# A change to a kernel

A Trainium2 kernel in raw Bass. Each change is traced through the code before it is run; then its result is given, and at the end why.

## The inputs

From the reference program:

~~~python
D_MODEL = 1024
BATCH = 1
SEQ = 1024
DEPTH = 1
DEC_BATCH = 8
DEC_SEQ = 1
PAST_LEN = 8192
PAGE_SIZE = 128
MIX_WIDTH = D_MODEL
SSM_WIDTH = MIX_WIDTH // 2
CONV_WIDTH = MIX_WIDTH - SSM_WIDTH
SSM_GROUP = 16
N_SSM_GROUPS = SSM_WIDTH // SSM_GROUP
SSM_STATE = 64
CONV_K = 3
CONV_HEADS = 8
D_FF = 2816
IN_PROJ_WIDTH = SSM_WIDTH + 3 * CONV_WIDTH
EPS = 1e-6
DT_MIN = 1e-3
DT_MAX = 1e-1
kernel_name = "hymba_s5_shortconv_macaron_step"
~~~

The reference program's inputs, by name, type and shape:

~~~text
x_prompt: float32 [1, 1024, 1024]
x_sample: float32 [8, 1, 1024]
state_ssm_re: float32 [1, 8, 32, 64]
state_ssm_im: float32 [1, 8, 32, 64]
state_conv: float32 [1, 8, 2, 512]
ffn1_norm: float32 [1, 1024]
ffn1_w_gate: float32 [1, 1024, 2816]
ffn1_w_up: float32 [1, 1024, 2816]
ffn1_w_down: float32 [1, 2816, 1024]
mix_norm: float32 [1, 1024]
w_in: float32 [1, 1024, 2048]
ssm_lambda_re: float32 [1, 32, 64]
ssm_lambda_im: float32 [1, 32, 64]
ssm_log_dt: float32 [1, 32]
ssm_b_re: float32 [1, 32, 64, 16]
ssm_b_im: float32 [1, 32, 64, 16]
ssm_c_re: float32 [1, 32, 16, 64]
ssm_c_im: float32 [1, 32, 16, 64]
ssm_d: float32 [1, 512]
ssm_w_glu: float32 [1, 512, 512]
ssm_b_glu: float32 [1, 512]
conv_w: float32 [1, 3, 512]
w_out: float32 [1, 1024, 1024]
ffn2_norm: float32 [1, 1024]
ffn2_w_gate: float32 [1, 1024, 2816]
ffn2_w_up: float32 [1, 1024, 2816]
ffn2_w_down: float32 [1, 2816, 1024]
final_norm: float32 [1024]
~~~

## The kernel

This version passes the check below. Parts that the changes do not touch are left out, as marked.

~~~python
from contextlib import ExitStack
import numpy as np
import concourse.bass as bass
from concourse import mybir
F32 = mybir.dt.float32
F32R = mybir.dt.float32r
ALU = mybir.AluOpType
ACT = mybir.ActivationFunctionType
P = 128
D = 1024
DC = D // P
SEQ = 1024
DEC = 8
S8 = 8
NK = SEQ // S8
NT = SEQ + DEC
TB = 3
TW = NT // TB
QW = TW // 4
NPAIR = TB * DC // 2
# ... lines 21 to 23 left out
FO = 4
W = 512
WC = W // P
G = 32
GP = G // 2
C16 = 16
NS = 64
EPS = 1e-6
UC = DEC + NK + DEC
XC = DEC + 1 + NK + DEC
YC = DEC + NK
# ... lines 35 to 41 left out
        self.slot, self.before = slot, before
    def full(self, bank):
        return 3 * self.before + bank + 1
    def at(self, step):
        return Unit(self.slot, self.before + step)
def plan():
    units, used, weights, loaded = {}, [0, 0], {}, [0, 0, 0]
    def weigh(name, slot, times=1):
        weights[name] = (slot, loaded[slot])
        loaded[slot] += times
    def add(name, slot, weighted=False, times=1, weights_in=None):
# ... lines 53 to 60 left out
    for j, slot in enumerate((1, 0, 2, 1)):
# ... lines 62 to 69 left out
    for c in range(WC):
        for what in ("xc", "gc", "gb"):
# ... lines 72 to 78 left out
    add("states", 0)
# ... lines 80 to 83 left out
UNITS, WEIGHTS = plan()
# ... lines 85 to 88 left out
for _c in range(WC):
    WEIGHTED += [("xc", _c), ("gc", _c), ("gb", _c)]
WEIGHTED += [("glu", j) for j in range(WC)]
DOWN1, DOWNC, DOWNS = 0, FO, FO + WC
TILES = TB * DC
# ... lines 94 to 117 left out
PLAIN_ORDER = [(n + i, half) for n in (0, 2, 4) for half in range(2) for i in range(2)]
BLOCKS = [(0, 0), (0, 1), (1, 2), (0, 2), (1, 1), (1, 0)]
UP_PLAIN = [(0, 2, "v"), (0, 0, "x"), (0, 1, "y"), (1, 2, "v"), (1, 0, "x"), (1, 1, "y")]
UP_ORDER = [(n, half) for n in range(6) for half in range(2)]
# ... lines 122 to 150 left out
def slot_free(t, slot):
# ... lines 152 to 154 left out
    steps = [products_before(e) + len(PLAIN_ORDER) * g + i + 1 for g in range(n) for i, (m, half) in enumerate(PLAINS[g][1])
             if slot_of(g, 2 * PLAINS[g][0][m][0] + half) == slot]
# ... lines 157 to 194 left out
TILE_AFTER = [5 + 38 * n // TILES for n in range(TILES)]
ORDINARY_AFTER = [3 + 34 * n // TILES for n in range(TILES)]
def hybrid_trunk(nc, a, o):
    ctx = ExitStack()
    def sb(name, shape, dt=F32, stack=ctx):
        return stack.enter_context(nc.sbuf_tensor(name, shape, dt))
    def sem(name):
        return ctx.enter_context(nc.semaphore(name))
    def dram(name, shape):
        return nc.dram_tensor(name, shape, F32, kind="Internal").ap()
    with ctx:
        HT = sb("HT", [P, DC, NT])
        st = ExitStack()
# ... lines 208 to 216 left out
        XRX = sb("XRX", [P, 3, 4, TW], F32, st)
        DQH2 = sb("DQH2", [P, 512], F32R, st)
        st.close()
        RAW = sb("RAW", [P, 3, D])
        WH = sb("WH", [P, 3, D], F32R)
        WL = sb("WL", [P, 3, D], F32R)
        IDENT = sb("IDENT", [P, P])
        ONES = sb("ONES", [P, P])
        S = sb("S", [P, NT])
        T = sb("T", [P, NT])
        GAIN = sb("GAIN", [P, 3, DC])
        EPSC = sb("EPSC", [P, 1])
        CW = sb("CW", [P, 3, WC])
        BG = sb("BG", [P, WC])
        CBT = sb("CBT", [P, WC, 2 * DEC])
        VOUT = sb("VOUT", [P, WC, 16])
        SS = sb("SS", [P, S8 + 1, 2])
        RS = sb("RS", [P, S8 + 1])
        RQ = sb("RQ", [QW, 2 * TB, 4])
        LRI = sb("LRI", [P, 3, GP])
        TMP = sb("TMP", [P, 14, GP])
        AP8 = sb("AP8", [P, S8, 3, GP])
        DT = sb("DT", [32, GP])
        DM = sb("DM", [32, C16])
        st = ExitStack()
        XD = sb("XD", [DEC, D], F32, st)
        JUNK = sb("JUNK", [P, D], F32, st)
# ... lines 244 to 250 stand in the diff
        HR = sb("HR", [P, 2, NT], F32, st)
# ... lines 252 to 257 stand in the diff
        CARR = sb("CARR", [P, 2, P], F32, st)
        CBUF = sb("CBUF", [16, W], F32, st)
        st.close()
        DQH1 = sb("DQH1", [P, 512], F32R, st)
        st2 = ExitStack()
        DQL1 = sb("DQL1", [P, 512], F32R, st2)
        st2.close()
        DQR1 = sb("DQR1", [P, 512], F32, st)
        st.close()
        R = sb("R", [P, NT])
        V = R
        st = ExitStack()
        BRAW = sb("BRAW", [P, 2, GP, C16], F32, st)
        PAR = sb("PAR", [96, P], F32, st)
        st.close()
        CS = sb("CS", [P, 2, P], F32, st)
        st.close()
        ST1 = sb("ST1", [P, 2, GP, GP], F32, st)
        ST2 = sb("ST2", [P, 2, GP, GP], F32, st)
        st.close()
        AST = [sb(f"AST{n}", [P, 512], F32, st) for n in range(2)]
# ... lines 279 to 284 stand in the diff
        st.close()
        ZH = sb("ZH", [P, WC, NT], F32R, st)
        ZL = sb("ZL", [P, WC, NT], F32R, st)
        st.close()
        sb("over_XH", [P, DC, NT], F32, st)
        LATE = []
        for n in range(DC):
            sb(f"over_XL{n}", [P, 2 * TW], F32, st)
            LATE.append(sb(f"LATE{n}", [P, TW], F32, st))
        st.close()
        st2 = ExitStack()
        sb("over_XHM", [P, 6, 4, TW], F32, st2)
        WOH, WOL, WOR = [None] * 3, [None] * 3, [None] * 3
        for n in range(3):
            WOH[n] = sb(f"WO{n}_hi", [P, D], F32R, st2)
            nest = ExitStack()
            WOL[n] = sb(f"WO{n}_lo", [P, D], F32R, nest)
            nest.close()
            WOR[n] = sb(f"WO{n}_raw", [P, D], F32, st2)
            if n == 0:
                sb("over_B23", [P, 8 * TW - 2 * D], F32, st2)
        st2.close()
        XHM = sb("XHM", [P, 6, 4, TW], F32R, st)
        st2 = ExitStack()
        XLM = sb("XLM", [P, 6, 4, TW], F32R, st2)
        st2.close()
        XRM = sb("XRM", [P, 6, 4, TW], F32, st)
        st.close()
        XH = sb("XH", [P, DC, NT], F32R)
        XL = sb("XL", [P, DC, NT], F32R)
        st = ExitStack()
        X = sb("X", [P, S8, D], F32, st)
        st.close()
        CA = sb("CA", [P, GP, 2, 9 * C16], F32, st)
        BD = sb("BD", [P, GP, 2, 2 * C16], F32, st)
# ... lines 320 to 324 left out
        sb("over_CA", [P, GP, 2, 9 * C16], F32, st)
        sb("over_BD", [P, GP, 2, 2 * C16], F32, st)
        KT = sb("KT", [32, GP, 15 * C16], F32, st)
        DTM = sb("DTM", [32, GP, C16], F32, st)
        st.close()
        U = sb("U", [P, G, UC], F32, st)
        XS = sb("XS", [P, 2 * GP, XC], F32, st)
# ... lines 332 to 334 left out
        ZT = sb("ZT", [P, WC, NT], F32, st)
# ... lines 336 to 346 left out
        def unit_slot(k):
            UH[k] = sb(f"U{k}_hi", [P, 512], F32R, st)
            UL[k], UR[k] = low(f"U{k}")
# ... lines 350 to 396 left out
        AB = [[BANKS[0][:, 0:512], BANKS[0][:, 512:1024], BANKS[2][:, 0:512]],
              [BANKS[1][:, 0:512], BANKS[1][:, 512:1024], BANKS[2][:, 512:1024]]]
        DB = [ctx.enter_context(nc.psum_tensor(f"bank_down{b}", [P, 512], F32)) for b in range(2)]
        UD = dram("u_scratch", [W, NT])
        ZD = dram("z_scratch", [W, NT])
        CAD = dram("ca_scratch", [P, GP * 2, 9 * C16])
        BSD = dram("bs_scratch", [P, GP, 2, P])
        BDD = dram("bd_scratch", [P, GP, 2, 2 * C16])
        T0D = dram("t0_scratch", [P, GP, 2, P])
        banks_full = [sem("banks_full_0"), sem("banks_full_1")]
        banks_free = [sem("banks_free_0"), sem("banks_free_1")]
# ... lines 408 to 412 left out
        down_full = sem("down_full")
        down_free = sem("down_free")
# ... lines 415 to 428 left out
        acc_done = sem("acc_done")
# ... lines 430 to 448 left out
        pool_step = sem("pool_step")
        ca_out = sem("ca_out")
# ... lines 451 to 454 left out
        t0_out = sem("t0_out")
# ... lines 456 to 461 left out
        scanned = sem("scanned")
        conv_step = sem("conv_step")
        conv_in = sem("conv_in")
        cb_zero = sem("cb_zero")
        y_tab = [sem(f"y_tab_{j}") for j in range(WC)]
# ... lines 467 to 490 left out
        h_raw = sem("h_raw")
        h_high = sem("h_high")
        h_split = sem("h_split")
        dq_in = [sem(f"dq_in_{n}") for n in range(5)]
        dq_hi = sem("dq_hi")
        dq_ready = sem("dq_ready")
        pair_full = sem("pair_full")
        pair_free = sem("pair_free")
        out_full = sem("out_full")
        block = ctx.enter_context(nc.Block())
        def cols(tb):
            return slice(tb * TW, (tb + 1) * TW)
        def norm_square(k, i):
            if i % 6 < 3:
                return SQ[:, (i % 6) * TW:(i % 6 + 1) * TW]
            return LATE[4 + i % 3][:, :] if k == 1 else S[:, cols(i % 3)]
        BANK = [{"x": AB[g][0], "y": AB[g][1], "v": AB[g][2]} for g in range(2)]
        def block_cols(e, tb):
            return cols(TB - 1 - tb) if e == 0 else cols(tb)
        def gated(e, block):
            return (S, T)[block[0]][:, block_cols(e, block[1])]
        def hidden(e, block):
            return HR[:, block[0], block_cols(e, block[1])]
        def h_block(p, n):
            return gated(ffn_of(p), UP_BLOCKS[n]) if p in PAIR0 else hidden(ffn_of(p), BLOCKS[n])
        def pair_of(k, m):
            return LATE[m % 4][:, :] if k == 1 else T[:, cols(m % 3)]
        def ring(i):
# ... lines 519 to 525 stand in the diff
        alone_order = [0, 1, 2, 3] * 5 + [0, 1, 0, 1]
        def down_bank(d, t):
            if not (isinstance(d, int) and d in alone):
                return DB[t % 2], TILES * d + t - 1
            n = alone_order[t]
            if n in alone_order[:t]:
                last = max(i for i in range(t) if alone_order[i] == n)
                return (DB[n] if n < 2 else alone[d][n - 2][0]), TILES * d + last + 1
            return (DB[n], TILES * d + t - 1) if n < 2 else alone[d][n - 2]
        def x_bank(s):
            if s < 6:
                return AB[1][1 + s % 2], s - 2 if s >= 2 else None
            return AB[1][2], s - 1
        def low_count(k, i):
            return xn_low, XN * k + i + 1
        def wait_xn(eng, k):
            eng.wait_ge(*low_count(k, XN - 1))
        def take(eng, unit, bank=0):
            if isinstance(unit.before, int) and 3 * unit.before + bank == 0:
                return
            eng.wait_ge(banks_free[unit.slot], 3 * unit.before + bank)
        def last_tile(d):
            return TILES * (d + 1)
        x_rows = a["x_prompt"].rearrange("b (k s) d -> (b k) s d", s=S8)
        xs_rows = a["x_sample"].rearrange("b t d -> (b t) d")
        w_in = a["w_in"][0]
        def columns(w, n, k=DC):
            return w.rearrange("(c p) m -> p c m", p=P)[:, 0:k, n * P:(n + 1) * P] if isinstance(n, int) \
                else w.rearrange("(c p) m -> p c m", p=P)[:, 0:k, bass.ds(n * P, P)]
        def weights_of(name):
# ... lines 556 to 558 left out
            first = {"u": 0, "xc": W, "gb": 2 * W, "gc": 3 * W}[what] // P
# ... lines 560 to 563 left out
        def _(sp):
# ... lines 565 to 646 left out
            sp.wait_ge(ca_out, 16)
# ... lines 648 to 655 left out
            sp.wait_ge(pair_full, TILES * PAIRS[0])
            sp.dma_start(BS[:, :, :, :], BSD).then_inc(tables_in, 16)
            sp.dma_start(BD[:, :, :, :], BDD).then_inc(tables_in, 16)
            sp.dma_start(CA[:, :, :, :].rearrange("p g r n -> p (g r) n"), CAD).then_inc(tables_in, 16)
            load(2, DOWNC, down_rows(a["w_out"][0], WC))
            wait_xn(sp, 1)
            for ri, name in enumerate(("state_ssm_re", "state_ssm_im")):
                sp.dma_start(CARR[:, ri, :], a[name][0].rearrange("b (g e) p -> (b g) (e p)", e=2)).then_inc(carr_in, 16)
            sp.dma_start(CBUF[:, :], a["state_conv"][0].rearrange("b r c -> (b r) c")).then_inc(carr_in, 16)
            def store_u(j):
                unit = UNITS[("u", j)]
                sp.wait_ge(banks_free[unit.slot], unit.full(2))
                sp.dma_start(UD[j * P:(j + 1) * P, :], (S, T)[j % 2][:, :]).then_inc(u_out[j], 16)
            store_u(0)
            load_named(("xc", 0))
            store_u(1)
            load_named(("gc", 0))
            store_u(2)
            load_named(("gb", 0))
            store_u(3)
            for j in range(WC):
                sp.wait_ge(u_out[j], 16)
            sp.wait_ge(u_zero, 1)
            ug = UD.rearrange("(g c) n -> c g n", c=C16)
            for s in range(S8):
                sp.dma_start(U[s * C16:(s + 1) * C16, :, DEC:DEC + NK], ug[:, :, s * NK:(s + 1) * NK]).then_inc(u_in, 16)
            with nc.allow_non_contiguous_dma(reason="32 bytes a row, small"):
                sp.dma_start(U[0:C16, :, 0:DEC], ug[:, :, SEQ:NT]).then_inc(u_in, 16)
                sp.dma_start(U[P - C16:P, :, DEC + NK:UC], ug[:, :, SEQ:NT]).then_inc(u_in, 16)
            sp.wait_ge(dt_k, 1)
            for s in range(S8):
                for g2 in range(2):
                    sp.dma_start(T0D[s * C16:(s + 1) * C16, :, g2, :],
                                 KT[g2 * C16:(g2 + 1) * C16, :, (7 - s) * C16:(7 - s) * C16 + P]).then_inc(t0_out, 16)
            for c in range(1, WC):
                for what in ("xc", "gc", "gb"):
                    load_named((what, c))
# ... lines 693 to 705 stand in the diff
                                 CAD[half, 8 * j:8 * j + 8, C16:]).then_inc(y_tab[j], 16)
            def load_z(j):
                sp.wait_ge(z_out[j], 16 * 9)
                sp.dma_start(ZT[:, j, :], ZD[j * P:(j + 1) * P, :]).then_inc(zt_in[j], 16)
            for j in range(WC):
                if j == WC - 1:
                    states = UNITS["states"]
                    sp.wait_ge(banks_full[states.slot], states.full(2))
                    load_z(0)
                    load_z(1)
                unit = UNITS[("y", j)]
                sp.wait_ge(banks_free[unit.slot], unit.full(2))
                zg = ZD[j * P:(j + 1) * P, :].rearrange("(g c) n -> c g n", c=C16)
                for t in range(S8):
                    sp.dma_start(zg[:, :, t * NK:(t + 1) * NK],
                                 Z[t * C16:(t + 1) * C16, j % 2, :, DEC:YC]).then_inc(z_out[j], 16)
                with nc.allow_non_contiguous_dma(reason="32 bytes a row, small"):
                    sp.dma_start(zg[:, :, SEQ:NT], Z[0:C16, j % 2, :, 0:DEC]).then_inc(z_out[j], 16)
            load_z(2)
            load_z(3)
            load(2, DOWNS, down_rows(a["w_out"][0], 0))
            for n in range(3):
                sp.dma_start(WOR[n][:, :], down_rows(a["w_out"][0], n + 1)).then_inc(wo_in[n], 16)
            sp.wait_ge(st_out, 2)
            for ri, (ps, ss) in enumerate((("re_prompt", "re_sample"), ("im_prompt", "im_sample"))):
                sp.dma_start(o[ps][0, 0].rearrange("(g e) p -> g (e p)", e=2), STO[0:GP, 2 + ri, :]).then_inc(small_out, 16)
                sp.dma_start(o[ss][0].rearrange("b (g e) p -> (b g) (e p)", e=2), STO[:, ri, :]).then_inc(small_out, 16)
# ... lines 733 to 742 left out
            sp.wait_ge(sums_done, 2 * NPAIR)
# ... lines 744 to 759 left out
        def _(pe):
# ... lines 761 to 768 left out
            def down_tile(d, par, tb, j):
# ... lines 770 to 775 left out
                else:
                    pe.wait_ge(down_free, free)
                out = out[:, 0:TW]
                m = slice(j * P, (j + 1) * P)
                product3(out, WH[:, slot, m], WL[:, slot, m], HH[:, par, cols(tb)], HL[:, par, cols(tb)], True, True
                         ).then_inc(down_full, 1)
            def down_start(d):
                slot, n = down_weights(d)
                pe.wait_ge(w_split[slot], n + 1)
            def down_block(d, par, tb):
                pe.wait_ge(h_ready, 3 * d + tb + 1)
                for j in range(DC):
                    down_tile(d, par, tb, j)
            def project(unit, weight, xh=XH, xl=XL, k=DC, x_wait=None, down=None):
                slot, number = weight
                pe.wait_ge(w_split[slot], number + 1)
                if down is not None:
                    down_start(down[0])
                for tb in range(TB):
# ... lines 795 to 800 left out
                    for c in range(k):
                        m = slice(c * P, (c + 1) * P)
# ... lines 803 to 808 left out
            def project_two(units, weights, k, after):
                for tb in range(TB):
                    for unit in units:
                        bank_wait(unit, tb)
                    for group in (((0, 1),) if k > 0 and tb < TB - 1 else ((0,), (1,))):
# ... lines 814 to 817 left out
                        for c in range(DC):
                            m = slice(c * P, (c + 1) * P)
# ... lines 820 to 829 left out
            def norm_sums(free, k, pairs):
                for m in pairs:
# ... lines 832 to 834 left out
                    pe.wait_ge(acc_done, NPAIR * (k - 1) + m + 1)
# ... lines 836 to 857 left out
            def keep_clock(bank, times):
                for n in range(times):
                    pe.transpose(bank[:, (n % 4) * P:(n % 4 + 1) * P], IDENT[:, :], IDENT[:, :])
            def x_transpose(s):
                pe.wait_ge(x_in[s], 16)
                for h in range(2):
                    if s > 0:
                        pe.wait_ge(xt_free[h], s)
                    for c in range(4 * h, 4 * h + 4):
                        m = slice(c * P, (c + 1) * P)
                        if s < S8:
                            last = pe.transpose(DB[h][:, (c % 4) * P:(c % 4 + 1) * P], X[:, s, m], IDENT[:, :])
                        else:
                            last = pe.transpose(DB[h][:, (c % 4) * DEC:(c % 4 + 1) * DEC], XD[:, m], IDENT[0:DEC, 0:DEC])
# ... lines 872 to 885 left out
            def parameters():
# ... lines 887 to 889 left out
                pe.transpose(DB[0][:, 0:96], PAR[:, :], IDENT[0:96, 0:96]).then_inc(par_full, 1)
                pe.wait_ge(c_in, 64)
                for ri in range(2):
                    if ri == 1:
                        pe.wait_ge(par_free, 1)
                    for q in range(4):
                        last = pe.transpose(DB[1 - ri][:, q * P:(q + 1) * P], CL[:, ri, q, :], IDENT[:, :])
                    last.then_inc(par_full, 1)
            keep_clock(AB[0][0], 20)
# ... lines 899 to 906 left out
            def pair_tile(p, n):
# ... lines 908 to 911 left out
                at = TILES * p + n
                if at >= 2:
                    pe.wait_ge(pair_free, at - 1)
                else:
                    pe.wait_ge(down_free, TILES * (DOWN1 + FO))
                hi, lo, _ = quarter(4 * p + q)
                out = DB[at % 2][:, 0:TW]
                rows = block_cols(ffn_of(p), tb)
                for x in range(2):
                    m = slice(256 * x + (j % 2) * P, 256 * x + (j % 2 + 1) * P)
# ... lines 922 to 948 left out
            def ffn_passes(e):
                for g in range(2):
# ... lines 951 to 953 left out
                    if e == 0 and g == 0:
                        down_start(DOWN1 + FO - 1)
                    for i, (n, half) in enumerate(PLAINS[g][1]):
                        f, tb, bank = PLAINS[g][0][n]
                        k, u = slot_of(t, 2 * f + half), PLAIN_X[tb][half]
                        pe.wait_ge(unit_ready[k], ready_count(t))
                        if half == 0 and n >= 3:
                            pe.wait_ge((silu_done, h_raw)[g], len(PLAIN) * PAIR0[e] + n - 2)
                        for c in range(4):
                            if e == 1 and g == 0:
                                pe.wait_ge(xu_ready[u], c + 1 + (u == T2))
                            m = slice(c * P, (c + 1) * P)
                            last = product3(BANK[g][bank][:, 0:TW], UH[k][:, m], UL[k][:, m], xh(e, u)[:, c], xl(e, u)[:, c],
                                            half == 0 and c == 0, half == 1 and c == 3)
                            if c == 3:
                                last.then_inc(products, 1)
                            if e == 0 and g == 0:
                                for n2 in range(TILES):
# ... lines 972 to 977 left out
                for t in range(FIRST[e] + 2, LAST_PASS[e] + 1):
                    p, g = divmod(t, 2)
                    for i, name in enumerate(ORDER):
# ... lines 981 to 985 left out
                        for c in range(4):
                            m = slice(c * P, (c + 1) * P)
# ... lines 988 to 991 left out
                            if g == 0:
                                for n in range(TILES):
# ... lines 994 to 1001 left out
            for n in range(TILES):
# ... lines 1003 to 1010 left out
            keep_clock(AB[0][0], 12)
            norm_sums(None, 1, (10, 11))
            keep_clock(AB[0][0], 8)
            project_two((UNITS[("u", 0)], UNITS[("u", 1)]), (WEIGHTS[("u", 0)], WEIGHTS[("u", 1)]), 1,
                        {(0, 1, 4): lambda: norm_spread(1, 2)})
            pe.wait_ge(pair_free, TILES * PAIRS[0])
# ... lines 1017 to 1034 left out
                                         start=ri == 0, stop=ri == 1)
                last.then_inc(banks_full[unit.slot], 1)
            unit = UNITS["carried"]
            pe.wait_ge(carr_in, 48)
            bank_wait(unit, 2)
            for ri in range(2):
                last = pe.transpose(AB[unit.slot][0][:, ri * P:(ri + 1) * P], CARR[:, ri, :], IDENT[:, :])
            last.then_inc(banks_full[unit.slot], 3)
            unit = UNITS["buffer"]
            bank_wait(unit, 2)
            for j in range(WC):
                last = pe.transpose(AB[unit.slot][0][:, j * 16:(j + 1) * 16], CBUF[:, j * P:(j + 1) * P],
                                    IDENT[0:16, 0:16])
            last.then_inc(banks_full[unit.slot], 3)
            for c in range(WC):
                project(UNITS[("xc", c)], WEIGHTS[("xc", c)])
                project(UNITS[("gc", c)], WEIGHTS[("gc", c)], down=None if c == 0 else (DOWNC + c - 1, (c - 1) % 2))
                project(UNITS[("gb", c)], WEIGHTS[("gb", c)])
                if c == 0:
                    keep_clock(DB[0], 60)
                    pe.wait_ge(u_in, 16 * 10)
                    for n, items in enumerate(V_BANKS):
                        unit, b = UNITS[("v", n // 3)], n % 3
                        bank_wait(unit, b)
                        for q, i in enumerate(items):
                            ri, g = divmod(i, GP)
                            for g2 in range(2):
                                half = slice(g2 * NS, (g2 + 1) * NS)
# ... lines 1063 to 1086 stand in the diff
            for ri in range(2):
                pe.transpose(AB[unit.slot][0][:, ri * P:(ri + 1) * P], DNEW[:, ri, :], IDENT[:, :])
                last = pe.transpose(AB[unit.slot][0][0:GP, (2 + ri) * P:(3 + ri) * P],
                                    XS[:, ri * GP:(ri + 1) * GP, DEC + NK], IDENT[:, :])
            last.then_inc(banks_full[unit.slot], 3)
            unit = UNITS["vout"]
            bank_wait(unit, 2)
            pe.wait_ge(conv_in, 4 * WC)
# ... lines 1095 to 1101 stand in the diff
                if n == 0:
                    pe.wait_ge(w_split[2], DOWNS + 1)
                pe.wait_ge(wo_ready, 2 * n + 1)
                pe.wait_ge(h_ready, 3 * (DOWNS + 2 * n + 1) + tb + 1)
                out, free = down_bank(d, DC * tb + m)
                if isinstance(free, Unit):
                    pe.wait_ge(banks_free[free.slot], free.full(2))
                else:
                    pe.wait_ge(down_free, free)
                block = slice(m * P, (m + 1) * P)
                pairs = [(WH[:, 2, block], WL[:, 2, block])] if n == 0 else []
                pairs += [(WOH[i][:, block], WOL[i][:, block]) for i in ((0,), (1, 2))[n]]
                for x, (hi, lo) in enumerate(pairs):
                    last = product3(out[:, 0:TW], hi, lo, HH[:, x, cols(tb)], HL[:, x, cols(tb)], x == 0, x == 1)
# ... lines 1116 to 1122 stand in the diff
                    for tb in range(TB):
                        for m in range(DC):
                            out_tile2(0, tb, m)
                    pe.wait_ge(down_free, TILES * DOWNS + 20)
                project(UNITS[("glu", j)], WEIGHTS[("glu", j)], ZH, ZL, WC, x_wait=zw if j == 0 else None)
            for tb in range(TB):
                for m in range(DC):
                    out_tile2(1, tb, m)
                    if (tb, m) in SUMS_AT:
                        norm_sums(UNITS[("glu", 3)], 2, (2 * SUMS_AT.index((tb, m)), 2 * SUMS_AT.index((tb, m)) + 1))
                    if (tb, m) in ((1, 5), (2, 7)):
                        norm_spread(2, tb - 1)
            pe.wait_ge(down_free, TILES * (DOWNS + 2))
            pe.wait_ge(banks_free[0], UNITS[("glu", 2)].full(2))
            pe.wait_ge(banks_free[1], UNITS[("glu", 3)].full(2))
            keep_clock(AB[0][0], 12)
            norm_sums(UNITS[("glu", 3)], 2, (10, 11))
            keep_clock(AB[0][0], 8)
            ffn_passes(1)
            p = LAST_PAIR[1]
            def out_tile(n):
                s = OUT_ORDER[n]
                if n == 0:
                    banks_of_ffn(1)
                if n >= 3:
                    pe.wait_ge(out_done, n - 2)
                pe.wait_ge(pair_free, TILES * p + DC * (n // 3 + 1))
                m = NK if s < S8 else DEC
# ... lines 1151 to 1154 left out
            for n in range(TILES):
# ... lines 1156 to 1163 left out
        def _(act):
            def split_hi(slot, n, k=DC, unit=None, down=None):
# ... lines 1166 to 1168 left out
                if down is not None:
                    act.wait_ge(down_full, last_tile(down))
                act.activation(WH[:, slot, 0:k * P], RAW[:, slot, 0:k * P], ACT.Copy).then_inc(w_hi[slot], 1)
            def h_hi(d, par, tb, wait, reuse=True):
                act.wait_ge(*wait)
                if reuse and not (isinstance(d, int) and d < 2):
                    act.wait_ge(down_full, TILES * (d - 1))
# ... lines 1176 to 1204 left out
            def norm(k, d, free_unit):
                def squares(tb, first, last):
                    for c in range(first, last):
                        i = DC * tb + c
                        if k == 1:
                            act.wait_ge(pair_free, TILES * LAST_PAIR[0] + DC * tb + c + 1)
                        else:
                            act.wait_ge(down_free, TILES * d + DC * tb + c + 1)
                        if i >= 6:
                            act.wait_ge(acc_done, NPAIR * (k - 1) + (i - 6) // 2 + 1)
                        act.activation(norm_square(k, i), HT[:, c, cols(tb)], ACT.Square).then_inc(sq_done, 1)
                def root(tb):
                    n = TB * (k - 1) + tb
                    act.wait_ge(sums_done, NPAIR * (k - 1) + DC // 2 * (tb + 1))
# ... lines 1219 to 1268 left out
            def ffn(which, down):
                ug, uu = UNITS["gate" + which], UNITS["up" + which]
                wg, wu = GATE[which], UP[which]
                def silu(f, blocks=range(TB)):
                    for tb in blocks:
# ... lines 1274 to 1279 left out
                        act.activation(S[:, cols(tb)], AB[0][tb][:, 0:TW], ACT.Silu).then_inc(banks_free[0], 1)
# ... lines 1281 to 1327 left out
            def x_spread(s):
                m = P if s < S8 else DEC
                spread(s, slice(s * P, s * P + m), x_bank(s)[0][:, 0:m])
            def x_copy(s):
                for h in range(2):
                    act.wait_ge(xt_full, 2 * s + h + 1)
                    act.activation(HT[:, 4 * h:4 * h + 4, s * P:s * P + P],
                                   DB[h][:, 0:4 * P].rearrange("p (c n) -> p c n", n=P), ACT.Copy).then_inc(xt_free[h], 1)
# ... lines 1336 to 1406 left out
            def ffn_passes(e):
                for t in range(FIRST[e] + 2, LAST_PASS[e] + 1):
# ... lines 1409 to 1432 left out
                    else:
                        act.wait_ge(pair_full, TILES * p)
# ... lines 1435 to 1473 left out
            act.wait_ge(down_full, TILES * (DOWN1 + FO))
# ... lines 1475 to 1507 left out
            for j in range(WC):
                unit = UNITS[("u", j)]
                dst = (S, T)[j % 2]
# ... lines 1511 to 1517 left out
                if j == 2:
                    split_hi(2, DOWNC, unit=unit)
                if j > 0:
                    next_split(WEIGHTED[j + 2])
            act.wait_ge(pair_full, TILES * PAIRS[0])
            for n in range(12):
# ... lines 1524 to 1529 left out
                else:
# ... lines 1531 to 1533 left out
                    act.activation(KT[:, 4 * (n - 8):4 * (n - 7), 7 * C16:], src, ACT.Copy
# ... lines 1535 to 1545 left out
            for c in range(WC):
                names = [("xc", c), ("gc", c), ("gb", c)]
# ... lines 1548 to 1552 left out
                else:
                    act.wait_ge(banks_free[UNITS[("gc", c - 1)].slot], UNITS[("gc", c - 1)].full(2))
                for tb in range(TB):
                    evict(unit, tb, S)
# ... lines 1557 to 1559 left out
                gu = UNITS[("gc", c)]
# ... lines 1561 to 1563 left out
                else:
                    act.wait_ge(h_ready, 3 * (DOWNC + c))
# ... lines 1566 to 1569 left out
                if c >= 1:
                    split_hi(2, DOWNC + c, down=DOWNC + c - 1)
                act.activation(VOUT[:, c, 0:DEC], V[:, SEQ:NT], ACT.Copy).then_inc(conv_in, 1)
                act.activation(VOUT[:, c, DEC:DEC + 2], ends[:, :, NK - 1], ACT.Copy).then_inc(conv_in, 1)
                if c == 0:
                    act.wait_ge(xs_zero, 1)
                    for n, items in enumerate(V_BANKS):
# ... lines 1577 to 1579 left out
                        src = AB[vu.slot][b][:, 0:len(items) * YC].rearrange("p (q n) -> p q n", n=YC)
                        act.activation(XS[:, items[0]:items[-1] + 1, DEC + 1:XC], src, ACT.Copy
# ... lines 1582 to 1584 left out
                for tb in range(TB):
                    h_hi(DOWNC + c, c % 2, tb, (banks_free[unit.slot], unit.full(tb)))
                if c in (0, WC - 1):
                    next_split(WEIGHTED[i + 4])
            for j in range(WC):
# ... lines 1590 to 1592 left out
                for b, items in enumerate(Y_BANKS):
                    act.wait_ge(banks_full[unit.slot], unit.full(b))
                    take(act, unit, b)
                    act.activation(Z[:, j % 2, items[0]:items[-1] + 1, :].rearrange("p g n -> p (g n)"),
                                   AB[unit.slot][b][:, 0:len(items) * YC], ACT.Gelu_apprx_tanh
                                   ).then_inc(banks_free[unit.slot], 1)
            unit = UNITS["states"]
# ... lines 1600 to 1612 left out
            y3 = UNITS[("y", 3)]
# ... lines 1614 to 1620 left out
            for j in range(WC):
                unit = UNITS[("glu", j)]
                for tb in range(TB):
# ... lines 1624 to 1627 left out
                    act.activation(S[:, cols(tb)], AB[unit.slot][tb][:, 0:TW], ACT.Sigmoid, bias=BG[:, j:j + 1]
                                   ).then_inc(banks_free[unit.slot], 1)
                for tb in range(TB):
                    if j >= 2:
                        act.wait_ge(down_full, TILES * DOWNS + DC * (tb + 1))
# ... lines 1633 to 1644 left out
            act.wait_ge(sums_done, 2 * NPAIR)
# ... lines 1646 to 1679 left out
            for n, s in enumerate(OUT_ORDER):
# ... lines 1681 to 1684 left out
                act.activation(S[0:m, 0:D], BANKS[n % 3][0:m, :], ACT.Square, accum_out=SS[0:m, s, 0:1]
# ... lines 1686 to 1690 left out
        def _(dve):
            def f(t):
                return t.bitcast(F32)
            def split_lo(slot, n, k=DC, half=None):
                if half is not None:
                    span = slice(half * (D // 2), (half + 1) * (D // 2))
                    dve.wait_ge(w_hi[slot], n + 1)
                    ins = dve.tensor_tensor(WL[:, slot, span], RAW[:, slot, span], f(WH[:, slot, span]), ALU.subtract)
                    if half == 1:
# ... lines 1700 to 1708 left out
            def add_tile(d, tb, j, scale):
                dve.wait_ge(down_full, TILES * d + DC * tb + j + 1)
# ... lines 1711 to 1716 left out
                ins.then_inc(down_free, 1)
            def add_block(d, tb, scale=0.5, weights=None):
                for j in range(DC):
                    add_tile(d, tb, j, scale)
                    if weights is not None and j in (2, 6):
                        split_lo(*weights, half=0 if j == 2 else 1)
# ... lines 1723 to 1741 left out
            def norm(k, d, scale, splits=()):
# ... lines 1743 to 1755 left out
                for tb in range(TB):
                    for j in range(DC):
                        if k == 1:
                            if DC * tb + j > 3:
                                pair_add(LAST_PAIR[0], DC * tb + j)
                            if tb == 1 and j in (1, 2, 3, 5):
                                split_lo(*WEIGHTS[splits[j // 3]], half=0 if j in (1, 3) else 1)
# ... lines 1763 to 1786 left out
            def ffn(which, down):
                ug, uu = UNITS["gate" + which], UNITS["up" + which]
                wg, wu = GATE[which], UP[which]
                def mul(n, tb):
# ... lines 1791 to 1798 left out
                    dve.tensor_tensor(T[:, cols(tb)], AB[1][tb][:, 0:TW], S[:, cols(tb)], ALU.mult
# ... lines 1800 to 1824 left out
                for tb in range(TB):
                    for j in range(DC):
                        add_tile(n + down - 1, tb, j, 0.5)
                        if tb == 1 and j in (0, 4):
                            split_lo(*WEIGHTS["last" + which], half=j // 4)
# ... lines 1830 to 1837 left out
            def parameters():
                dve.wait_ge(par_full, 1)
                for n in range(3):
                    last = dve.tensor_copy(LRI[:, n, :], DB[0][:, 32 * n:32 * n + GP])
# ... lines 1842 to 1844 left out
                for ri in range(2):
                    dve.wait_ge(par_full, 2 + ri)
                    for g2 in range(2):
                        half = slice(g2 * NS, (g2 + 1) * NS)
                        src = DB[1 - ri][half, :].rearrange("p (g e c) -> p g e c", e=2, c=C16)[:, :, g2, :]
                        dve.tensor_scalar(CA[half, :, ri, 0:C16], src, (1.0, -1.0)[ri], None, ALU.mult).then_inc(c_done, 1)
# ... lines 1851 to 1853 left out
            def x_tile(s):
                m = P if s < S8 else DEC
                for h in range(2):
                    dve.wait_ge(xt_full, 2 * s + h + 1)
                    dve.tensor_copy(HT[:, 4 * h:4 * h + 4, s * P:s * P + m],
                                    DB[h][:, 0:4 * m].rearrange("p (c n) -> p c n", n=m)).then_inc(xt_free[h], 1)
# ... lines 1860 to 1867 left out
            def x_scaled(tb, last_tile, after={}):
                if tb == 0:
                    dve.wait_ge(gain_in, 16)
                dve.wait_ge(spread_free, last_tile + 1)
                for h in range(2):
                    dve.wait_ge(xt_free[h], last_tile + 1)
# ... lines 1874 to 1897 left out
            def pair_add(p, n):
                tb, j = tile_of(p, n)
                at = TILES * p + n
                dve.wait_ge(pair_full, at + 1)
                ht = HT[:, j, block_cols(ffn_of(p), tb)]
                dve.scalar_tensor_tensor(ht, DB[at % 2][:, 0:TW], 0.5, ht, ALU.mult, ALU.add).then_inc(pair_free, 1)
# ... lines 1904 to 1951 left out
            def ffn_passes(e):
                for t in range(FIRST[e] + 2, LAST_PASS[e] + 1):
                    p, g = divmod(t, 2)
                    more = t < LAST_PASS[e]
                    if g == 1:
                        dve.wait_ge(pair_full, TILES * p)
                    for i, name in enumerate(ORDER):
                        if g == 0:
                            for n in range(TILES):
# ... lines 1961 to 2085 left out
            for j in range(WC):
                next_lo(WEIGHTED[j + 2])
                if j == 2:
                    split_lo(2, DOWNC)
            unit = UNITS[("tab", 3)]
            dve.wait_ge(banks_free[unit.slot], unit.full(2))
            dve.tensor_tensor(DTM[:, :, :], DM[:, :].rearrange("p (o c) -> p o c", o=1).broadcast_to([32, GP, C16]),
                              DT[:, :].rearrange("p (g o) -> p g o", o=1).broadcast_to([32, GP, C16]), ALU.mult
                              ).then_inc(kt_done, 1)
            dve.wait_ge(kt_done, 1)
            skip = KT[:, :, 7 * C16:8 * C16]
# ... lines 2097 to 2105 left out
            for c in range(WC):
                i = WEIGHTED.index(("xc", c))
                xu, gu, bu = UNITS[("xc", c)], UNITS[("gc", c)], UNITS[("gb", c)]
                if c == 0:
                    dve.wait_ge(banks_full[vb.slot], vb.full(2))
                for tb in range(TB):
                    if c > 0:
                        add_block(DOWNC + c - 1, tb, 1.0, WEIGHTS[WEIGHTED[i + 2]] if tb == 1 else None)
                    dve.wait_ge(banks_full[gu.slot], gu.full(tb))
                    dve.wait_ge(banks_free[xu.slot], xu.full(tb))
                    if c > 0:
                        dve.wait_ge(h_ready, 3 * (DOWNC + c - 1) + 3)
                    take(dve, gu, tb)
                    dve.tensor_tensor(V[:, cols(tb)], AB[gu.slot][tb][:, 0:TW], S[:, cols(tb)], ALU.mult
# ... lines 2120 to 2134 left out
                if c >= 1:
                    split_lo(2, DOWNC + c)
# ... lines 2137 to 2139 left out
                tap(T[:, SEQ:NT], buf[:, :, 1], 1)
                tap(T[:, SEQ:NT], buf[:, :, 0], 0)
                if 1 <= c < WC - 1:
                    next_lo(WEIGHTED[i + 4])
                for tb in range(TB):
# ... lines 2145 to 2148 left out
                    if tb >= 1 and c >= 1:
                        h_lo(DOWNC + c, c % 2, tb - 1)
                for tb in range(TB) if c == 0 else (TB - 1,):
                    h_lo(DOWNC + c, c % 2, tb)
# ... lines 2153 to 2158 left out
            add_block(DOWNC + 3, 0, 1.0)
            next_lo(("glu", 1))
            add_block(DOWNC + 3, 1, 1.0)
            for j in range(DC):
                add_tile(DOWNC + 3, 2, j, 1.0)
# ... lines 2164 to 2169 left out
            for j in range(WC):
                unit = UNITS[("glu", j)]
                for tb in range(TB):
                    dve.wait_ge(banks_free[unit.slot], unit.full(tb))
                    dve.wait_ge(h_ready, 3 * (DOWNS + j - 1) + tb + 1)
                    dve.tensor_tensor(T[:, cols(tb)], S[:, cols(tb)], ZT[:, j, cols(tb)], ALU.mult
# ... lines 2176 to 2229 left out
            for n in range(4, TILES):
# ... lines 2231 to 2240 left out
        def _(pool):
# ... lines 2242 to 2259 left out
            def norm(k):
                for m in range(NPAIR):
                    pool.wait_ge(sq_done, XN * (k - 1) + 2 * m + 2)
                    ring = 4 if k == 1 else 3
                    if m >= ring:
                        pool.wait_ge(sums_done, NPAIR * (k - 1) + m - ring + 1)
                    pool.tensor_tensor(pair_of(k, m), norm_square(k, 2 * m), norm_square(k, 2 * m + 1), ALU.add).then_inc(acc_done, 1)
# ... lines 2267 to 2269 left out
            for e in range(2):
                pool.tensor_copy(PAR[64:64 + GP, e * NS:(e + 1) * NS],
                                 TMP[64:64 + GP, 0, e:e + 1].broadcast_to([GP, NS])).then_inc(par_set, 1)
# ... lines 2273 to 2275 left out
            for ri, name in enumerate(("ssm_c_re", "ssm_c_im")):
                src = a[name][0].rearrange("(q g) c p -> (g c) q p", q=4)
                for twice in range(2):
                    pool.dma_start(CL[:, ri, :, twice * NS:(twice + 1) * NS], src).then_inc(c_in, 16)
# ... lines 2280 to 2332 left out
            def over(x, n=C16):
# ... lines 2334 to 2337 left out
            def bs(ri, s):
                return BS[:, :, ri, s * C16:(s + 1) * C16]
            def ca(ri, j):
                return CA[:, :, ri, j * C16:(j + 1) * C16]
            def rotate(out_r, out_i, in_r, in_i, cr, ci, sign):
                tt(D1, in_r, over(cr), ALU.mult)
                tt(D2, in_i, over(ci), ALU.mult)
                tt(out_r, D1, D2, ALU.subtract if sign == 1 else ALU.add)
                tt(D1, in_i, over(cr), ALU.mult)
                tt(D2, in_r, over(ci), ALU.mult)
# ... lines 2348 to 2352 left out
            for ri in range(2):
                chain(pool.tensor_copy(BD[0:NS, :, ri, 0:C16], BS[0:NS, :, ri, 7 * C16:]))
                chain(pool.tensor_copy(BD[NS:P, :, ri, C16:], BS[NS:P, :, ri, 7 * C16:]))
# ... lines 2356 to 2359 left out
            pool.dma_start(CAD, CA[:, :, :, :].rearrange("p g r n -> p (g r) n")).then_inc(ca_out, 16)
# ... lines 2361 to 2381 left out
            tt(DM[:, :], IDENT[0:32, 0:C16], IDENT[0:32, C16:32], ALU.add)
# ... lines 2383 to 2420 left out
            pool.wait_ge(ca_out, 16)
            chain(pool.memset(KT[:, :, 0:7 * C16], 0.0))
# ... lines 2423 to 2425 left out
            pool.memset(U[:, :, 0:DEC], 0.0)
            chain(pool.memset(U[:, :, DEC + NK:UC], 0.0))
            pool.nop().then_inc(u_zero, 1)
            pool.wait_ge(t0_out, 16 * 16)
            pool.memset(XS[:, :, DEC:DEC + 1], 0.0)
# ... lines 2431 to 2433 left out
            for ri in range(2):
                chain(pool.tensor_copy(XS[:, ri * GP:(ri + 1) * GP, 0:DEC],
                                       CS[:, ri, :].rearrange("p (t g) -> p g t", g=GP)))
            pool.nop().then_inc(xs_zero, 1)
            v3 = UNITS[("v", 3)]
            pool.wait_ge(banks_free[v3.slot], v3.full(2))
            v2 = UNITS[("v", 2)]
            pool.wait_ge(banks_free[v2.slot], v2.full(2))
            main = XS[:, :, DEC + 1:DEC + 1 + NK].rearrange("p g (b i) -> p g b i", i=8)
            def power(i, what, n, both):
                x = (AP8[:, i, what, :] if i >= 0 else t({0: 12, 1: 13, 2: 11}[what]))
                x = x.rearrange("p (r g o) -> p r g o", r=1, o=1)
                return x.broadcast_to([P, 2, GP, n]) if both else x[:, 0].broadcast_to([P, GP, n])
            def advance(dst, src, i, n):
                t1, t2 = ST1[:, :, :, 0:n], ST2[:, :, :, 0:n]
                halves = (slice(0, GP), slice(GP, 2 * GP))
                src4 = src.rearrange("p (r g) n -> p r g n", r=2)
                dst4 = dst.rearrange("p (r g) n -> p r g n", r=2)
                pool.tensor_tensor(t1, src4, power(i, 0, n, True), ALU.mult).then_inc(pool_step, 1)
                pool.tensor_tensor(t2[:, 0], src[:, halves[1], :], power(i, 2, n, False), ALU.mult).then_inc(pool_step, 1)
                count[0] += 2
                tt(t2[:, 1], src[:, halves[0], :], power(i, 1, n, False), ALU.mult)
                tt(dst4, dst4, t1, ALU.add)
                tt(dst4, dst4, t2, ALU.add)
            for i in range(1, 8):
                advance(main[:, :, :, i], main[:, :, :, i - 1], 0, 16)
            for b in range(1, 16):
                advance(main[:, :, b, 7:8], main[:, :, b - 1, 7:8], 7, 1)
            for i in range(7):
                advance(main[:, :, 1:16, i], main[:, :, 0:15, 7], i, 15)
            advance(XS[:, :, XC - DEC:XC], XS[:, :, 0:DEC], -1, DEC)
            for ri in range(2):
# ... lines 2466 to 2477 stand in the diff
            norm(2)
            ffn_passes(1)
_OUTS = [("y_prompt", (1, SEQ, D)), ("y_sample", (DEC, 1, D)), ("re_prompt", (1, 1, G, NS)), ("im_prompt", (1, 1, G, NS)),
         ("conv_prompt", (1, 1, 2, W)), ("re_sample", (1, DEC, G, NS)), ("im_sample", (1, DEC, G, NS)),
         ("conv_sample", (1, DEC, 2, W))]
def kernel(**inputs):
    import concourse.bacc as bacc
    from concourse.bass_utils import run_bass_kernel_spmd
    nc = bacc.Bacc("TRN2", target_bir_lowering=False, num_devices=1)
    arrays, ins, outs = {}, {}, {}
    for name, value in inputs.items():
        arrays["in_" + name] = np.ascontiguousarray(value)
        ins[name] = nc.dram_tensor("in_" + name, arrays["in_" + name].shape, F32, kind="ExternalInput").ap()
    for name, shape in _OUTS:
        outs[name] = nc.dram_tensor("out_" + name, shape, F32, kind="ExternalOutput").ap()
    hybrid_trunk(nc, ins, outs)
    result = run_bass_kernel_spmd(nc, [arrays], core_ids=[0]).results[0]
    return tuple(result["out_" + name] for name, _ in _OUTS)
~~~

## The check

Each version is built for the chip and then run in the instruction-level simulator with its race detector on. The run must end, and the outputs must be finite and agree with the reference within bounds. A version can fail by a data race, a semaphore race, a deadlock, NaN or inf, wrong values, a read of memory that it has not written, or a refusal by the build. The simulator fills memory that was never written with NaN and refuses most reads of bytes that still belong to an earlier tile.

## Change 1, to the kernel above

~~~diff
--- before.py
+++ after.py
@@ -244,7 +244,7 @@
         st.close()
         WT = sb("WT", [P, GP, 2, P], F32, st)
         st.close()
-        sb("over_HH", [P, 2 * NT], F32, st)
+        HHR = sb("over_HH", [P, 2, NT], F32, st)
         st2 = ExitStack()
         B12 = sb("B12", [P, 4, TW], F32, st2)
         st2.close()
@@ -252,6 +252,7 @@
         st.close()
         HH = sb("HH", [P, 2, NT], F32R)
         HL = sb("HL", [P, 2, NT], F32R)
+        CB0 = [x[:, 0, 0:8 * P].rearrange("p (n g m) -> p n g m", g=2, m=P) for x in (HHR, HR)]
         st = ExitStack()
         PROD = sb("PROD", [P, 2, GP, C16], F32, st)
         st.close()
@@ -279,6 +280,7 @@
         st.close()
         SQ = sb("SQ", [P, NT])
         st = ExitStack()
+        T0FIRST = [x[:, 0:8 * P].rearrange("p (n g m) -> p n g m", g=2, m=P) for x in (SQ, S)]
         T0 = sb("T0", [P, GP, 2, P], F32, st)
         CB = sb("CB", [P, GP, 2, 2, P], F32, st)
         Z = sb("Z", [P, 2, 8, YC], F32, st)
@@ -519,7 +521,7 @@
             return (S, T)[i % 6 // 3][:, (i % 3) * TW:(i % 3 + 1) * TW]
         OB = [(AB[0][0], AB[0][1]), (AB[1][0], AB[1][1]), (AB[0][2], AB[1][2])]
         alone = {
-            DOWNC + WC - 1: ((AB[0][1], UNITS[("gc", 3)]), (AB[0][2], UNITS[("gc", 3)])),
+            DOWNC + WC - 1: ((AB[0][1], UNITS["states"]), (AB[0][2], UNITS["states"])),
             DOWNS: ((AB[1][1], UNITS[("glu", 1)]), (AB[1][2], UNITS[("glu", 1)])),
             DOWNS + 1: ((AB[0][1], UNITS[("glu", 2)]), (AB[0][2], UNITS[("glu", 2)])),
         }
@@ -693,13 +695,25 @@
                 load(2, DOWNC + c, down_rows(a["w_out"][0], WC + c))
             load_named(("glu", 0))
             load_named(("glu", 1))
+            sp.wait_ge(t0_out, 16 * 16)
+            sp.wait_ge(ca_out, 16)
+            sp.wait_ge(down_full, last_tile(DOWNC + 2))
+            ca_rows = CAD.rearrange("p (g r) n -> p g r n", r=2)
+            for ri in range(2):
+                for g2 in range(2):
+                    half = slice(g2 * NS, (g2 + 1) * NS)
+                    sp.dma_start(CB0[ri][half, :, g2, :], ca_rows[half, 0:4, ri, C16:]).then_inc(y_tab[0], 16)
+            sp.wait_ge(scanned, 1)
+            sp.dma_start(T0FIRST[0], T0D[:, 0:4]).then_inc(y_tab[0], 16)
+            gates = UNITS[("gc", 3)]
+            sp.wait_ge(banks_free[gates.slot], gates.full(2))
+            sp.dma_start(T0FIRST[1], T0D[:, 4:8]).then_inc(y_tab[1], 16)
             last = UNITS[("gb", 3)]
             sp.wait_ge(banks_full[last.slot], last.full(2))
-            sp.wait_ge(t0_out, 16 * 16)
-            sp.wait_ge(ca_out, 16)
-            for j in range(WC):
+            for j in range(1, WC):
                 q = slice(4 * j, 4 * j + 4)
-                sp.dma_start(T0[:, q], T0D[:, q]).then_inc(y_tab[j], 16)
+                if j >= 2:
+                    sp.dma_start(T0[:, q], T0D[:, q]).then_inc(y_tab[j], 16)
                 for g2 in range(2):
                     half = slice(g2 * NS, (g2 + 1) * NS)
                     sp.dma_start(CB[half, q, :, g2, :].rearrange("p g r n -> p (g r) n"),
@@ -1063,24 +1077,22 @@
                                 last = pe.matmul(AB[unit.slot][b][half, q * YC:(q + 1) * YC], WT[:, g, ri, half],
                                                  U[:, 2 * g + g2, DEC:UC], start=True, stop=True)
                         last.then_inc(banks_full[unit.slot], 2 if n == len(V_BANKS) - 1 else 1)
-            d = DOWNC + 3
-            down_start(d)
-            down_block(d, d % 2, 0)
-            pe.wait_ge(down_free, TILES * d + DC)
-            keep_clock(DB[0], 20)
             pe.wait_ge(scanned, 1)
             for j in range(WC):
                 unit = UNITS[("y", j)]
-                pe.wait_ge(y_tab[j], 48)
-                pe.wait_ge(cb_zero, 2 * j + 2)
+                pe.wait_ge(y_tab[j], 80 if j == 0 else 48)
+                pe.wait_ge(cb_zero, 4 + 2 * j)
                 for b, items in enumerate(Y_BANKS):
                     bank_wait(unit, b)
                     for q, i in enumerate(items):
                         g = 8 * j + i
+                        n = g // 2
+                        t0 = T0FIRST[j][:, n % 4, g % 2, :] if j < 2 else T0[:, n, g % 2, :]
+                        cr, ci = [CB0[ri][:, n, g % 2, :] if j == 0 else CB[:, n, ri, g % 2, :] for ri in range(2)]
                         out = AB[unit.slot][b][:, q * YC:(q + 1) * YC]
-                        pe.matmul(out, T0[:, g // 2, g % 2, :], U[:, g, 0:YC], start=True, stop=False)
-                        pe.matmul(out, CB[:, g // 2, 0, g % 2, :], XS[:, g // 2, 0:YC], start=False, stop=False)
-                        last = pe.matmul(out, CB[:, g // 2, 1, g % 2, :], XS[:, GP + g // 2, 0:YC], start=False, stop=True)
+                        pe.matmul(out, t0, U[:, g, 0:YC], start=True, stop=False)
+                        pe.matmul(out, cr, XS[:, n, 0:YC], start=False, stop=False)
+                        last = pe.matmul(out, ci, XS[:, GP + n, 0:YC], start=False, stop=True)
                     last.then_inc(banks_full[unit.slot], 1)
             unit = UNITS["states"]
             bank_wait(unit, 2)
@@ -1095,7 +1107,9 @@
             for j in range(WC):
                 last = pe.transpose(AB[unit.slot][0][0:16, j * P:(j + 1) * P], VOUT[:, j, :], IDENT[:, :])
             last.then_inc(banks_full[unit.slot], 3)
-            for tb in range(1, TB):
+            d = DOWNC + 3
+            down_start(d)
+            for tb in range(TB):
                 down_block(d, d % 2, tb)
             def out_tile2(n, tb, m):
                 d = DOWNS + n
@@ -1116,7 +1130,7 @@
                 last.then_inc(down_full, 1)
             y3 = UNITS[("y", 3)]
             pe.wait_ge(banks_free[y3.slot], y3.full(2))
-            keep_clock(AB[y3.slot][2], 44)
+            keep_clock(AB[y3.slot][2], 12)
             zw = [(z_ready, 4), (z_ready, 8), (z_ready, 12)]
             for j in range(WC):
                 if j == WC - 1:
@@ -2466,12 +2480,16 @@
                 chain(pool.tensor_copy(DNEW[:, ri, :].rearrange("p (t g) -> p g t", g=GP),
                                        XS[:, ri * GP:(ri + 1) * GP, XC - DEC:XC]))
             pool.nop().then_inc(scanned, 1)
+            pool.wait_ge(down_full, last_tile(DOWNC + 2))
+            for ri in range(2):
+                for g2 in range(2):
+                    pool.memset(CB0[ri][g2 * NS:(g2 + 1) * NS, :, 1 - g2, :], 0.0).then_inc(cb_zero, 1)
             last = UNITS[("gb", 3)]
             pool.wait_ge(banks_full[last.slot], last.full(2))
-            for j in range(WC):
+            for j in range(1, WC):
                 for g2 in range(2):
                     pool.memset(CB[g2 * NS:(g2 + 1) * NS, 4 * j:4 * j + 4, :, 1 - g2, :], 0.0).then_inc(cb_zero, 1)
-            pool.wait_ge(cb_zero, 2 * WC)
+            pool.wait_ge(cb_zero, 4 + 2 * (WC - 1))
             pool.wait_ge(conv_step, 6 * WC)
             for k in PLAIN_HI:
                 unit_lo(FIRST[1], k)
~~~

### Trace

1. The hunks in order.
 a. `over_HH` gets the name `HHR` and shape [P, 2, NT]; its size stays 8256 bytes a partition.
 b. `CB0`: two [P, 4, 2, 128] views, over row 0 of `HHR` and of `HR`.
 c. `T0FIRST`: two views of the same shape, over `SQ` and `S`.
 d. `alone[DOWNC + 3]`: banks AB[0][1] and AB[0][2] now wait for unit "states", not ("gc", 3).
 e. SP: four `CB0` loads and two `T0FIRST` loads come earlier. The loop starts at j=1, and `T0` loads only for j≥2. Semaphores: y_tab[0], y_tab[1].
 f. PE: the block-0 down tiles, their `down_free` wait and 20 clock transposes go; y operands and wait counts change.
 g. PE: all three blocks of d=7 follow "vout".
 h. `keep_clock` goes from 44 to 12.
 i. Pool: four memsets of `CB0`, six of `CB`, and final count 4 + 2·3.

2. Place of `CB0`. After a `st.close()`, `over_HH` starts where `HH` later starts. 2·1032·4 = 8256 bytes is 258·32, so no padding shifts the next tensor. `B12` is on `st2` and closed before `HR`, so `HR` has the bytes of `HL`. The view takes elements 0 to 1023 of a 1032-element row: exactly parity 0 of `HH` and of `HL`, leaving parity 1 alone.

3. Who holds parity 0 at that time? DOWNC is 4. The conv products use d = 4..7 with parity c % 2, so d=6 uses 0 and d=7 uses 1. Both new writers wait for `down_full` ≥ last_tile(6) = 24·7 = 168. PE raises it once per completed tile, so 168 means that the last d=6 product has finished reading. The ACT and DVE accesses for d=6 precede `h_ready`, which `down_block` and its peers wait for. The d=7 halves go to parity 1 and survive until the late down blocks.

4. The next write to parity 0 is d=8, from glu 0. DVE makes its product after `banks_free` of glu 0, which ACT raises after `banks_full` of glu 0. PE issues glu 0 after y 0, and the Trainium skill (TensorE page) states that matmuls start and complete in program order. So y 0 has finished with `CB0` by then. Parity 1 is next written for d=9, whose `h_hi` waits for `down_full` ≥ 24·8 = 192, after every d=7 tile.

5. `CB0` contents. `ca_rows[half, 0:4, ri, C16:]` is [64, 4, 128], since 9·16−16 = 128. The destination `CB0[ri][half, :, g2, :]` is [64, 4, 128]. The old rows 8j..8j+7 at j=0 are the same g=0..3, r=0..1. For g2=0 the DMA fills partitions 0..63 of g=0, and for g2=1 partitions 64..127 of g=1. The memsets fill `1 - g2` on the same halves. Every byte read by y 0 is written once, and the two writers are disjoint.

6. Is `T0FIRST[0]` over bytes still in use? `ST1` and `ST2` are 2048 bytes each, starting after `R`, where `SQ` also starts; the scan writes them. The DMA waits for `scanned`. That nop is a sequencer instruction, which signals dispatch only, but the DNEW copies before it go through `chain`, and `pool.wait_ge(cb_zero, ...)`-style waits are how Pool work is held; the body of `chain` is left out. The old kernel's `pe.wait_ge(scanned, 1)` depends on the same property to read XS and DNEW. `CS` also lies there, but its copies to XS are before the scan. The next printed use of `SQ` is `norm_square(2, i)`, behind down tiles of DOWNS and later, hence after y 0.

7. Is `T0FIRST[1]` over live data in `S`? ACT evicts xc 3 into S, and DVE reads S in `V = AB * S`. The DMA waits for `banks_free` of gc 3, full(2), which the third such product meets. ACT's own reuse rule agrees: before evicting xc c into S it waits for gc c−1 full(2). The next printed writer is the glu 0 sigmoid, which needs `banks_full` of glu 0, after y 1 on PE. The gb product and its split lines are partly left out; nothing printed makes them touch S.

8. `y_tab` counts. y_tab[0]: four CB0 loads and one T0FIRST load, 5·16 = 80, and PE waits for 80. y_tab[1]: one T0FIRST and two CB, 48. y_tab[2] and [3]: one T0 and two CB, 48. Each wait is for the full total, so no partial completions of several DMAs can satisfy it early.

9. `cb_zero` counts. j=0 waits for 4, after the CB0 memsets. j=1 waits for 6, j=3 for 10. Pool's final wait is 10, equal to 4+6. Could a later memset fill the count for an earlier one? The j=1 memsets follow on the same engine after CB0; a completion count per instruction in queue order covers the needed prefix, as in the old 2j+2 scheme.

10. Indices. g = 8j+i with i=0..7. j=0: n = 0..3. j=1: n = 4..7, n % 4 = 0..3, matching `T0D[:, 4:8]`. j=3: n = 12..15 from `T0` and `CB`. XS uses n and GP+n as before. `CB[:, n, ri, g%2, :]` at j≥1 is the old operand. All operands are F32 SBUF on 128 partitions, and outputs stay inside one bank.

11. Banks for d=7. t=0: DB[0], wait `down_free` ≥ 167, the count after d=6 tile 22, which used DB[0]. t=1: DB[1], wait 168. t=2: AB[0][1], wait for "states" full(2). t=3: AB[0][2], same. t=6: last=2, wait 168+3 = 171. t=19: last=15, wait 184. t=22: DB[0], last=20, wait 189. These agree with the bank contents. "states" itself was preceded by `bank_wait(unit, 2)`, so the previous slot-0 unit is drained too.

12. The removed `down_free` wait kept block-0 tiles apart from y 0 in slot 0. Those tiles now come after every y unit. For glu 0 in slot 0, tiles 18 and 19 are still the last in AB[0][1..2], as before, and glu 0 follows `z_ready`, whose DVE side is left out but unchanged in order.

13. Can t=2 wait for ever? It needs "states" drained. ACT handles `unit = UNITS["states"]` right after its y evictions; the body is left out. DVE's next work is `add_block(DOWNC + 3, 0)`, which now blocks until after "vout". Beyond DVE's earlier conv work, the y chain needs SP, Pool, ACT and PE only, as printed. ACT's y evictions wait for banks and possibly z_out. If a hidden ACT line waited for d=7's `down_full` before draining "states", a cycle would form. No printed line does.

14. SP order. The new waits for 168, `scanned` and gc 3 precede the gb 3 wait, and gb 3's weights are already loaded. PE reaches 168 inside gc 3 with DVE draining DB; neither needs later SP work. Pool's scan needs v units and t0_out, both earlier. No cycle closes here.

15. `keep_clock` at 12 writes AB[1][2] only, after y 3 is drained; the number affects time alone. `Z` overlays later storage, and ACT writes it only after `banks_full` of y 0, which PE raises after gb 3. Storage sizes do not grow.

16. Weighing: no fault found. The riskiest new access is the `CB0` load into HH/HL parity 0, closed by `sp.wait_ge(down_full, last_tile(DOWNC + 2))` and by PE order before glu 0. Next are `T0FIRST[1]` in S and the "states" wait, where ACT lines are unseen. The forecast is a pass, with small residue on a deadlock or race in left-out lines.

Verdict before the run: it passes the check (chance of passing: 83 in 100).

### Result

The version passed the check.

## Why change 1 passed

A near version failed with a data race:

~~~text
RaceCondition: Single-core race (core 0)
WRITE(SQ) without proper synchronization with prior op READ(ST2) which is Pool instruction #386, but this WRITE is only synchronized with Pool instructions through #356. The current op is SDMA packets on HWDGE queue of SP (qSPDynamicHW) engines 0,1,2,3,4,5,6,7,8,9,10,11,12,13,14,15 (#182 on engine 0).
Prior Instruction I-23300 :  PL TensorTensor wait:S[pool_step]>=230 out=[dt.float32@XS_set+15:[[4640, 128], [145, 32], [8, 16]]] in=[dt.float32@XS_set+15:[[4640, 128], [145, 32], [8, 16]], dt.float32@ST2_set:[[512, 128], [1, 512]]] op=AluOpType.add  update:S[pool_step]++1
[cut]
~~~

From that version to this one:

~~~diff
--- before.py
+++ after.py
@@ -694,10 +694,7 @@
                     load_named((what, c))
                 load(2, DOWNC + c, down_rows(a["w_out"][0], WC + c))
-                if c == 2:
-                    sp.wait_ge(t0_out, 16 * 16)
-                    sp.wait_ge(acc_done, NPAIR)
-                    sp.dma_start(T0FIRST[0], T0D[:, 0:4]).then_inc(y_tab[0], 16)
             load_named(("glu", 0))
             load_named(("glu", 1))
+            sp.wait_ge(t0_out, 16 * 16)
             sp.wait_ge(ca_out, 16)
             sp.wait_ge(down_full, last_tile(DOWNC + 2))
@@ -707,4 +704,6 @@
                     half = slice(g2 * NS, (g2 + 1) * NS)
                     sp.dma_start(CB0[ri][half, :, g2, :], ca_rows[half, 0:4, ri, C16:]).then_inc(y_tab[0], 16)
+            sp.wait_ge(scanned, 1)
+            sp.dma_start(T0FIRST[0], T0D[:, 0:4]).then_inc(y_tab[0], 16)
             gates = UNITS[("gc", 3)]
             sp.wait_ge(banks_free[gates.slot], gates.full(2))
~~~

`SQ` starts where `ST1` starts, and `ST2` follows `ST1`. The two temporaries take 2048 bytes each, and `T0FIRST[0]` spans 4·2·128·4 = 4096 bytes, so the early load overwrites both. They are the scan's working buffers: `advance` writes them and reads them back. `sp.wait_ge(scanned, 1)` before the `T0FIRST[0]` load keeps that load behind the scan. The `pool.nop().then_inc(scanned, 1)` follows every `advance` and the chained DNEW copies.

In the near version the load stood in the loop at `c == 2`, behind `t0_out` and `sp.wait_ge(acc_done, NPAIR)`. Neither follows the scan. `t0_out` counts the stores from `KT` to `T0D`, which Pool waits for before the scan, and `acc_done` at 12 counts the pair sums of the first `norm`. The message names the result: a WRITE(SQ) by SP's DMA against READ(ST2) by Pool #386, with ordering only through #356. The output starts at column 15 = DEC + 1 + 6 with 16 steps of 8, so it is `tt(dst4, dst4, t2)` in the first scan loop at i = 6. The rule comes from the code's overlay and the message: a DMA into bytes that an engine's compute instructions have read must wait for the last of those readers.

The `CB0` loads are held separately by `sp.wait_ge(down_full, last_tile(DOWNC + 2))`, at 168.

The trace in hindsight. The forecast was right. Step 6 decided it: it found that `SQ` lies over `ST1` and `ST2` and closed this with the wait for `scanned`. The last step nevertheless ranked `CB0` as the riskiest access. The counts 168, 192, 80, 48 and 10 and the bank waits 167, 171, 184 and 189 recount correctly. Step 6 rested on the left-out body of `chain` and partly on the old kernel's wait, step 7 on left-out conv lines, step 12 on slots set in left-out lines, and step 13 on the left-out "states" lines of ACT. For the checker, the pass settles the doubts about a hidden deadlock and about `S`. It settles neither for a chip, where this is not run.

To carry over. When a load is moved earlier into bytes that other tensors use as scratch, list every tensor at that address. Check that the load's wait is signalled after the scratch's last reader, and not by an earlier phase of the same engine.
